# A change to a kernel

A Trainium2 kernel in raw Bass. Each change is traced through the code before it is run; then its result is given, and at the end why.

## The inputs

From the reference program:

~~~python
D_MODEL = 1024
BATCH = 1
SEQ = 256
DEPTH = 1
N_META = 16
CHUNK = 64
N_PAD = CHUNK - N_META
GLA_HEADS = 4
GLA_DK = 128
GLA_DV = 256
GLA_KEY = GLA_HEADS * GLA_DK
GLA_VAL = GLA_HEADS * GLA_DV
GATE_RANK = 16
GATE_TAU = 16.0
SSM_WIDTH = D_MODEL
SSM_GROUP = 16
SSM_GROUPS = SSM_WIDTH // SSM_GROUP
SSM_STATE = 64
D_FF = 4 * D_MODEL
EPS = 1e-6
Q_END = GLA_KEY
K_END = Q_END + GLA_KEY
V_END = K_END + GLA_VAL
R_END = V_END + GLA_VAL
A_END = R_END + GATE_RANK
U_END = A_END + SSM_WIDTH
G1_END = U_END + D_MODEL
IN_WIDTH = G1_END + D_MODEL
MEM_LEN = 256
M_HEADS = 4
M_DV = D_MODEL // 8
M_DQK = M_DV // 2
M_CONV = 4
M_CHUNK = 64
A_HEADS = 8
A_KV_HEADS = 2
A_DH = 64
WINDOW = 128
A_BLOCK = 128
X_HEADS = 4
X_DH = D_MODEL // X_HEADS
P_HEADS = 8
P_NKEYS = 128
P_EXPERTS = P_NKEYS * P_NKEYS
P_KEY_DIM = 128
P_TOPK = 16
P_TOKEN_BLOCK = 128
P_IN = sum(IN_SIZES)
MIX_WIDTH = M_HEADS * M_DV + A_HEADS * A_DH
_drawn_inputs = setup_inputs
def setup_inputs(seed=0):
    out = dict(first_inputs(seed))
    for name, value in second_inputs(seed + 1).items():
        if name != "x":
            out[name + "_2"] = value
    return out
def setup_inputs(seed=0):
    import zlib
    import numpy as np
    out = dict(_drawn_inputs(seed))
    spreads = {}
    factors = {'a_re': 8.0,
     'b_re': 3.515,
     'b_im': 3.522,
     'c_re': 3.534,
     'c_im': 3.562,
     'b_glu': 4.306,
     'g_mix_2': 7.583,
     'conv_b_2': 8.0,
     'b_igate_2': 200.0,
     'g_mhead_2': 8.0,
     'sinks_2': 8.0,
     'g_cross_2': 8.0,
     'g_mem_2': 8.0,
     'g_ffn_2': 8.0,
     'w_pq_2': 6.686,
     'sub_keys1_2': 6.816,
     'sub_keys2_2': 6.85,
     'expert_down_2': 7.399,
     'expert_up_2': 6.68,
     'g_final_2': 23.064}
    for name, (base, spread) in spreads.items():
        noise = np.random.default_rng([zlib.crc32(name.encode()), seed]).standard_normal(out[name].shape)
        drawn = base * np.exp(spread * noise) if base else spread * noise
        out[name] = __import__('jax').numpy.asarray(drawn.astype(out[name].dtype))
    for name, factor in factors.items():
        out[name] = (out[name] * factor).astype(out[name].dtype)
    return out
~~~

## The kernel

This version passes the check below. Parts that the changes do not touch are left out, as marked.

~~~python
from contextlib import ExitStack
import numpy as np
import concourse.bass as bass
from concourse import mybir
F32 = mybir.dt.float32
I32 = mybir.dt.int32
U32 = mybir.dt.uint32
ALU = mybir.AluOpType
ACT = mybir.ActivationFunctionType
AX = mybir.AxisListType
P = 128
D = 1024
KT = D // P
EPS = 1e-6
SEQ, META = 256, 16
T1 = META + SEQ
T2 = SEQ
CW = 256
RING = 4
FF = 4 * D
GH, GDK, GDV, GCH = 4, 128, 256, 64
GSTART = [0] + [META + GCH * i for i in range(SEQ // GCH)]
TOK1 = [(0, META), (META, P), (META + P, P)]
SG, SN, SHG = 64, 64, 16
ST = SG * SN // P
STAB = 4
ARENA = 16672
EARLY, PAIR, LATE = 16, 17, 12
KEYS = EARLY + 16 * PAIR + 44
MH, MQK, MV = 4, 64, 128
AH, AKV, ADH = 8, 2, 64
XH, XD = 4, 256
PH, PK, PTOP, PEXP = 8, 128, 16, 128 * 128
STEPS = [([0, 1, 2, 3], [1, 3]), ([4, 5, 6, 7], [5, 6, 7]), ([8, 9, 10, 11], [9, 11]), ([12, 13, 14, 15], [13, 15])]
STEPS0 = [(rows, []) for rows, _ in STEPS[:3]] + STEPS[3:]
# ... lines 36 to 42 stand in the diff
MAXNEG = -3.0e38
COLS = {}
_n = 0
for _name, _w in [("g_mix_pre", 8), ("g_mix_post", 8), ("g_ffn_pre", 8), ("g_ffn_post", 8), ("b_gate", 4),
                  ("gla_norm_g", 8), ("d_skip", 8), ("b_glu", 16), ("g_mix_2", 8), ("conv_w_2", 16),
                  ("conv_b_2", 4), ("g_mhead_2", 4), ("g_cross_2", 8), ("g_mem_2", 8), ("g_ffn_2", 8),
                  ("b_igate_2", 1), ("b_fgate_2", 1), ("sinks_2", 8)]:
    COLS[_name] = (_n, _w)
    _n += _w
NCOLS = _n
STREAM = [("u", 4), ("qk", 4), ("v", 4), ("r", 4), ("zg", 4), ("zs", 4), ("w_glu", 8), ("w_o_gla", 4),
          ("w_out", 4), ("xk0", 2), ("w_ff1", 16), ("w_ff2", 16), ("xk1", 2), ("xva", 3),
          ("mqk_mo", 4), ("aq_mv", 4), ("w_out_2", 4), ("xvb", 1), ("xq", 4), ("xo", 4), ("pq", 8)]
FIRST = {}
_n = 0
for _name, _w in STREAM:
    FIRST[_name] = _n
    _n += _w
NCHUNK = _n
def layout(x):
    c = np.ascontiguousarray
    w1, w2 = x["w_in"][0], x["w_in_2"][0]
    b = np.cumsum([0, 512, 512, 1024, 1024, 16, 1024, 1024, 1024])
    q, k, v, r, al, u, zg, zs = (w1[:, b[i]:b[i + 1]] for i in range(8))
    b2 = np.cumsum([0, 256, 256, 512, 512, 4, 4, 512, 128, 128])
    mq, mk, mv, mo, mi, mf, aq, ak, av = (w2[:, b2[i]:b2[i + 1]] for i in range(9))
    pair = np.arange(AH).reshape(2, 4).T.reshape(-1)
    aqp = aq.reshape(D, AH, ADH)[:, pair].reshape(D, -1)
    wo2 = x["w_out_2"][0]
    wo2 = np.concatenate([wo2[:512], wo2[512:].reshape(AH, ADH, D)[pair].reshape(-1, D)])
    def chunks(m):
        kk, n = m.shape
        return m.reshape(kk // D, KT, P, n // CW, CW).transpose(3, 0, 2, 1, 4).reshape(-1, P, KT * CW)
    g = {"u": u, "qk": np.concatenate([q, k], 1), "r": r, "zg": zg, "zs": zs, "v": v, "w_glu": x["w_glu"][0],
         "w_o_gla": x["w_o_gla"][0], "w_out": x["w_out"][0], "w_ff1": x["w_ff1"][0], "w_ff2": x["w_ff2"][0],
         "xk0": x["w_xk_2"][0][:, :2 * CW], "xk1": x["w_xk_2"][0][:, 2 * CW:],
         "xva": x["w_xv_2"][0][:, :3 * CW], "xvb": x["w_xv_2"][0][:, 3 * CW:], "mqk_mo": np.concatenate([mq, mk, mo], 1),
         "aq_mv": np.concatenate([aqp, mv], 1), "w_out_2": wo2, "xq": x["w_xq_2"][0], "xo": x["w_xo_2"][0],
         "pq": x["w_pq_2"][0]}
    fm = lambda m: m.reshape(-1, KT, P).transpose(2, 1, 0)
    table = np.zeros((P, NCOLS), np.float32)
    for name, (at, n) in COLS.items():
        v0 = x[name].reshape(-1)
        if name == "conv_w_2":
            table[:, at:at + n] = x[name][0].reshape(4, 4, P).transpose(2, 1, 0).reshape(P, 16)
        elif name in ("b_igate_2", "b_fgate_2"):
            table[0:4, at] = v0
        elif name == "sinks_2":
            table[:, at:at + n] = v0[None, pair]
        else:
            table[:, at:at + n] = v0.reshape(n, P).T
    h = np.concatenate([x["meta_tokens"], x["x"][0]], 0)
    cre, cim = (x[n][0].reshape(ST, 2, SHG, SN) for n in ("c_re", "c_im"))
    def cmat(m):
        o = np.zeros((2, SN, ST, 2, SHG), np.float32)
# ... lines 98 to 106 left out
    out = {
        "xT": fm(h), "w": np.concatenate([chunks(g[n]) for n, _ in STREAM]), "cols": table,
# ... lines 109 to 114 left out
        "g_final": np.broadcast_to(x["g_final_2"][None], (P, D)),
# ... lines 116 to 118 left out
def build(nc, a):
# ... lines 120 to 124 left out
    ring = sb("ring", [P, RING, KT, CW])
    feat = sb("feat", [P, 10, 8, T1])
    H, XN, SQ, UU, YS, QK, RR, ZG, ZS, EX = (feat[:, i] for i in range(10))
    FFH = feat[:, 3:7].rearrange("p s k t -> p (s k) t")[:, :, 0:T2]
    XNB, UUB, YSB, QKB, RRB, ZGB, ZSB, EXB = (s[:, :, META:T1] for s in (XN, UU, YS, QK, RR, ZG, ZS, EX))
    ZSF, YSF = ZS[:, :, 0:T2], YS[:, :, 0:T2]
    VT = sb("VT", [P, 3, D])
# ... lines 132 to 145 left out
    def carve(shape):
        n = int(np.prod(shape))
        v = arena[:, at[0]:at[0] + n]
        at[0] += n
        assert at[0] <= ARENA, at[0]
        if len(shape) == 2:
            v = v.rearrange("p (a b) -> p a b", a=shape[0])
        if len(shape) == 3:
            v = v.rearrange("p (a b c) -> p a b c", a=shape[0], b=shape[1])
        return v
    COS = carve([2 * STAB, T1])
    SIN = carve([2 * STAB, T1])
    BD = [carve([8, P]) for _ in range(2)]
    CM = [carve([ST, 2 * SHG]) for _ in range(3)]
    P1, P2, ZZ = (carve([2, T1]) for _ in range(3))
    WW = [carve([2, T1]) for _ in range(2)]
    R1, R2 = ([carve([2, T1]) for _ in range(4)] for _ in range(2))
    s5_end = at[0]
    SEL = VT[:, 0].rearrange("p (q c) -> p q c", q=8)
    LT = carve([4, ST])
    TURN, PROD = SQ[:, 0:4], SQ[:, 4:8]
    at[0] = 0
    GA, GB, GC, GE, GF, GI, GK = (carve([GH, T1]) for _ in range(7))
# ... lines 169 to 176 left out
    s_w = [sem(f"s_w{j}") for j in range(RING)]
# ... lines 178 to 217 left out
    def root_act(i):
# ... lines 219 to 221 left out
        (nc.scalar.activation(RT[:, 0, 0:T2], psN[:, 0:T2], ACT.Sqrt, bias=epsc[:, 0:1], scale=1.0 / D)
         .then_inc(s_rt, 1))
    def squares_act(j, src):
        nc.scalar.activation(SQ[:, 2 * j:2 * j + 2, 0:T2], src, ACT.Square).then_inc(s_sqp, 1)
    def memory_squares_act():
        nc.scalar.wait_ge(s_mem, 16)
        for half in range(2):
            v = slice(4 * half, 4 * half + 4)
            nc.scalar.activation(SQ[:, v, 0:T2], MEM[:, v], ACT.Square).then_inc(s_sqm, 1)
    def memory_sums_pe():
        for k in range(KT):
            if k % 4 == 0:
                nc.tensor.wait_ge(s_sqm, k // 4 + 1)
            mm = nc.tensor.matmul(psN[:, 0:T2], ones[:, :], SQ[:, k, 0:T2], start=(k == 0), stop=(k == KT - 1))
        mm.then_inc(s_ms, 1)
    def sums_pe(i, j):
# ... lines 238 to 240 left out
        for k in (2 * j, 2 * j + 1):
            mm = nc.tensor.matmul(psN[:, 0:T2], ones[:, :], SQ[:, k, 0:T2], start=(k == 0), stop=(k == KT - 1))
        if j == 3:
            mm.then_inc(s_ms, 1)
    def norm0_act():
        for half in range(2):
            v = slice(4 * half, 4 * half + 4)
            nc.scalar.wait_ge(s_x[half], 16)
            nc.scalar.activation(SQ[:, v], H[:, v], ACT.Square).then_inc(s_sq0, 1)
        nc.scalar.wait_ge(s_ms, 1)
        nc.scalar.activation(RT[:, 0, 0:T1], psN[:, 0:T1], ACT.Sqrt, bias=epsc[:, 0:1], scale=1.0 / D).then_inc(s_rt, 1)
    def norm0_pe():
        for k in range(KT):
            if k % 4 == 0:
                nc.tensor.wait_ge(s_sq0, k // 4 + 1)
            mm = nc.tensor.matmul(psN[:, 0:T1], ones[:, :], SQ[:, k], start=(k == 0), stop=(k == KT - 1))
# ... lines 257 to 293 left out
    def dense_pe(first, n, x, T, hook=None):
        def body(it):
            for j in range(RING):
                slot, b = (first + j) % RING, 2 * ((first + j) % 2)
                nc.tensor.wait_ge(s_w[slot], ((first + j) // RING + it + 1) * 16)
                if first + j >= 2:
                    nc.tensor.wait_ge(s_dev, first + j - 1 + RING * it)
                for m in range(2):
                    for k in range(KT):
                        mm = nc.tensor.matmul(psD[:, b + m, 0:T], ring[:, slot, k, m * P:(m + 1) * P],
# ... lines 304 to 311 left out
    def dense_act(first, n, T, out):
        def body(it):
            for j in range(RING):
                b = 2 * ((first + j) % 2)
                nc.scalar.wait_ge(s_chunk, first + j + 1 + RING * it)
# ... lines 317 to 324 left out
    BR, BI = (s[:, 0:4].rearrange("p k t -> p (k t)")[:, 0:8 * P].rearrange("p (q n) -> p q n", q=8) for s in (ZG, ZS))
# ... lines 326 to 617 left out
    def gla_state_pe(c):
# ... lines 619 to 625 left out
        for h in range(GH):
            mm = nc.tensor.matmul(psB[:, h // 2, (h % 2) * GDV:(h % 2) * GDV + GDV],
                                  KST[r:r + n, g, h, :], VT[r:r + n, g, h * GDV:(h + 1) * GDV],
# ... lines 629 to 653 left out
    def gla_out_pe(g):
# ... lines 655 to 658 left out
        for h in range(GH):
            for m in range(2):
# ... lines 661 to 663 left out
                mm = nc.tensor.matmul(o, VT[0:n, g, vcol:vcol + P], SCT[0:n, g, h, 0:n], start=True,
# ... lines 665 to 671 left out
    def gla_out_act(g):
# ... lines 673 to 677 left out
        nc.scalar.activation(SQ[:, :, t0 - META:t0 - META + n], QK[:, :, t0:t0 + n], ACT.Square).then_inc(s_osq, 1)
# ... lines 679 to 683 left out
    def gla_pe_norm():
        nc.tensor.wait_ge(s_osq, 2)
        for h in range(GH):
            for m in range(2):
                mm = nc.tensor.matmul((psB[:, 0], psB[:, 1], psY, psN)[h][:, 0:T2], ones[:, :], SQ[:, 2 * h + m, 0:T2],
# ... lines 689 to 705 left out
    CALLS = [24 if n == "v" else 16 for n, _ in FILL]
    filled = [0]
    def fill(n):
        for i in range(filled[0], min(filled[0] + n, sum(CALLS))):
# ... lines 710 to 715 left out
            slot = c % RING
            if e == 0:
                nc.tensor.wait_ge(s_w[slot], (c // RING + 1) * 16)
# ... lines 719 to 721 left out
            if name == "v":
# ... lines 723 to 726 left out
                mm = nc.tensor.matmul(psD[0:w, g == 0, (g == 2) * CW:(g == 2) * CW + CW], XN[:, k, t0:t0 + w],
                                      ring[:, slot, k, :], start=(k == 0), stop=(k == KT - 1), skip_group_check=True)
            else:
# ... lines 730 to 733 left out
                mm = nc.tensor.matmul(psD[:, m, 0:x.shape[2]], ring[:, slot, k, m * P:(m + 1) * P], x[:, k],
# ... lines 735 to 740 left out
    def halves(calls):
        n, at_ = 0, 0
        for (name, _), w in zip(FILL, CALLS):
# ... lines 744 to 748 left out
    def drain(upto):
        for i in range(drained[0], upto):
# ... lines 751 to 756 left out
            if name == "v" and m == 0:
                dst, src = VT[:, 1:3, j * CW:(j + 1) * CW], psD[:, 0, :].rearrange("p (g n) -> p g n", g=2)
            elif name == "v":
                dst, src = VT[0:META, 0, j * CW:(j + 1) * CW], psD[0:META, 1, 0:CW]
# ... lines 761 to 765 left out
    def chunk_pe(first, j, x, T, fresh=None, ready=None, clear=None, mid=None):
        c = first + j
        nc.tensor.wait_ge(s_w[c % RING], (c // RING + 1) * 16)
        if c >= 2:
            nc.tensor.wait_ge(s_dev, clear or c - 1)
        for m in range(2):
            for k in range(KT):
# ... lines 773 to 776 left out
                mm = nc.tensor.matmul(psD[:, 2 * (c % 2) + m, 0:T], ring[:, c % RING, k, m * P:(m + 1) * P],
# ... lines 778 to 786 left out
    def glu_half(i):
        c, m = FIRST["w_glu"] + i // 2, i % 2
        if m == 0:
            nc.tensor.wait_ge(s_w[c % RING], (c // RING + 1) * 16)
            nc.tensor.wait_ge(s_dev, c - 1)
        for k in range(KT):
            mm = nc.tensor.matmul(psD[:, 2 * (c % 2) + m, 0:T2], ring[:, c % RING, k, m * P:(m + 1) * P], YSB[:, k],
# ... lines 794 to 805 left out
    def ff2_pe(x, T):
        first = FIRST["w_ff2"]
        for mg in range(4):
            for kg in range(RING):
                c = first + 4 * mg + kg
                nc.tensor.wait_ge(s_w[c % RING], (c // RING + 1) * 16)
# ... lines 812 to 817 left out
                for m in range(2):
                    for k in range(KT):
                        mm = nc.tensor.matmul(psD[:, 2 * (mg % 2) + m, 0:T], ring[:, c % RING, k, m * P:(m + 1) * P],
                                              x[:, KT * kg + k], start=(kg == 0 and k == 0),
                                              stop=(kg == RING - 1 and k == KT - 1), skip_group_check=True)
# ... lines 823 to 833 left out
    XV = YS.rearrange("p k t -> p (k t)")[:, 0:2 * D].rearrange("p (s n) -> p s n", s=2)
    MQKP = QK[:, 0:4, :]
    MO = QK[:, 4:8, 0:T2]
    AQ = RR[:, 0:4, 0:T2]
    MVT = RR[:, 4:8].rearrange("p k t -> p (k t)")[:, 0:2 * 512].rearrange("p (s n) -> p s n", s=2)
    CAT = ZS[:, :, 0:T2]
    QX = EX[:, :, 0:T2]
    OX = QK[:, :, 0:T2]
    DEL = ZG[:, :, 0:T2]
    at[0] = 0
    WKV = carve([KT, CW])
    AK = carve([T2])
    AV = carve([2, P])
    MQK = carve([4, T2])
    NEGC = carve([P])
    MASK3 = carve([3, P])
    ROWS = carve([5, T2])
    SELH = carve([MH, P])
    ACOL = carve([2, MH])
    EXPM = carve([MH, T2])
    DTE = carve([MH, 3 * P])
    PTM = carve([MH, 3 * P])
    HM, RH = (UU.rearrange("p k t -> p (k t)")[:, i * MH * T2:(i + 1) * MH * T2].rearrange("p (h t) -> p h t", h=MH)
              for i in range(2))
    SB = carve([AH, 3 * P])
    MX, NMX, SUM, ESK = (carve([2, AH]) for _ in range(4))
    assert at[0] <= ARENA - KT * T2
    at[0] = 0
    XP = carve([XH, 2, T2])
    XPT = carve([XH, 2, T2])
    XMX, XNM, XSM, XRC = (carve([XH, 2]) for _ in range(4))
    at[0] = 0
    QH = feat[:, 3:5].rearrange("p s k t -> p (s k) t")[:, :, 0:T2]
    SCO = feat[:, 5:7].rearrange("p s k t -> p (s k t)")[:, 0:4096].rearrange("p (t x n) -> p t x n", t=2, x=16)
    XTOK, ACC = (feat[:, i].rearrange("p k t -> p (k t)")[:, 0:2 * D].rearrange("p (t d) -> p t d", t=2)
                       for i in (7, 9))
    SKT = carve([2, PK])
    VAL = carve([2, PTOP])
    IDX = carve([2, PTOP]).bitcast(U32)
    IDF = carve([2, PTOP])
    CS = carve([PTOP, PTOP])
    OH = carve([2, PTOP, PTOP])
    TV = carve([2, PH, PTOP])
    POS = carve([1, PTOP]).bitcast(U32)
    PA = carve([2, PTOP]).bitcast(U32)
    PAF = carve([2, PTOP])
    SELK = carve([2, PTOP])
    EID = carve([2, PH * PTOP]).bitcast(U32)
    IOTA = carve([PTOP])
    IOI = carve([PTOP]).bitcast(I32)
    GT = carve([2, PH, PTOP])
    GM = carve([2 * PH])
    AD = carve([2, PH * PTOP])
    DIAG = carve([NT, P])
    COEF = carve([2, PH * PTOP])
    ACB = VT[:, 2]
# ... lines 890 to 898 stand in the diff
     s_woc) = (sem(n) for n in (
         "s_mem", "s_kv", "s_c2", "s_if", "s_ifl", "s_conv", "s_silu", "s_mrow", "s_acol", "s_acs", "s_rb", "s_em",
         "s_dt", "s_de", "s_ms2", "s_pt", "s_num", "s_hm", "s_hsq", "s_hs", "s_hr", "s_cat", "s_akv", "s_aks",
         "s_ws", "s_wsb", "s_wmx", "s_wex", "s_wpn", "s_wt", "s_wtc", "s_wo_", "s_woc"))
    def tok_pe(first, j, x, mid=None):
        c = first + j
        nc.tensor.wait_ge(s_w[c % RING], (c // RING + 1) * 16)
        nc.tensor.wait_ge(s_dev, c - 1)
        for g in range(2):
            for k in range(KT):
                mm = nc.tensor.matmul(psD[:, 2 * (c % 2) + g, 0:CW], x[:, k, g * P:(g + 1) * P], ring[:, c % RING, k, :],
                                      start=(k == 0), stop=(k == KT - 1))
            if g == 0 and mid:
                mid()
        mm.then_inc(s_chunk, 1)
    def tok_act(first, j, dst):
        c = first + j
        nc.scalar.wait_ge(s_chunk, c + 1)
        (nc.scalar.activation(dst, psD[:, 2 * (c % 2):2 * (c % 2) + 2, 0:CW], ACT.Identity).then_inc(s_dev, 1))
    def pair_act(first, j, dst, func=ACT.Identity):
        c = first + j
        nc.scalar.wait_ge(s_chunk, c + 1)
        (nc.scalar.activation(dst, psD[:, 2 * (c % 2):2 * (c % 2) + 2, 0:T2], func).then_inc(s_dev, 1))
    def small2_pe():
        nc.tensor.wait_ge(s_kv, 16)
        for i in range(2):
            for k in range(KT):
                mm = nc.tensor.matmul(psY[0:MH, i * T2:(i + 1) * T2], wif[:, k, MH * i:MH * i + MH], XN2[:, k],
                                      start=(k == 0), stop=(k == KT - 1))
        mm.then_inc(s_if, 1)
        for k in range(KT):
            mm = nc.tensor.matmul(psB[:, 0, 0:T2], WKV[:, k, 0:P], XN2[:, k], start=(k == 0), stop=(k == KT - 1))
        for g in range(2):
            for k in range(KT):
                mm = nc.tensor.matmul(psB[:, 1, g * P:(g + 1) * P], XN2[:, k, g * P:(g + 1) * P], WKV[:, k, P:2 * P],
                                      start=(k == 0), stop=(k == KT - 1))
        mm.then_inc(s_akv, 1)
    def small2_act(link):
        nc.scalar.wait_ge(s_if, 1)
        r = ROWS[0:MH]
        nc.scalar.activation(r[:, 3], psY[0:MH, 0:T2], ACT.Identity, bias=col("b_igate_2", 0)[0:MH])
        link(nc.scalar.activation(r[:, 4], psY[0:MH, T2:2 * T2], ACT.Identity, bias=col("b_fgate_2", 0)[0:MH]))
        link(nc.scalar.activation(r[:, 0], r[:, 4], ACT.Abs))
        link(nc.scalar.activation(r[:, 0], r[:, 0], ACT.Exp, scale=-1.0))
        nc.scalar.activation(r[:, 0], r[:, 0], ACT.Ln, bias=1.0).then_inc(s_ifl, 1)
        nc.scalar.wait_ge(s_akv, 1)
        nc.scalar.activation(AK, psB[:, 0, 0:T2], ACT.Identity)
        nc.scalar.activation(AV[:, :, :], psB[:, 1, 0:2 * P].rearrange("p (g n) -> p g n", g=2),
                             ACT.Identity).then_inc(s_aks, 1)
    def conv_dve(link):
        for i in range(4):
            for k in range(4):
                x = MQKP[:, k, i:i + T2]
                if i == 0:
# ... lines 953 to 1035 left out
    def mnorm_act():
        nc.scalar.wait_ge(s_hm, MH)
        nc.scalar.activation(SQ[:, 0:MH, 0:T2], HM[:, :, :], ACT.Square).then_inc(s_hsq, 1)
# ... lines 1039 to 1041 left out
    def mnorm_pe():
        nc.tensor.wait_ge(s_hsq, 1)
        for h in range(MH):
            mm = nc.tensor.matmul(psB[:, h // 2, (h % 2) * T2:(h % 2) * T2 + T2], ones[:, :], SQ[:, h, 0:T2],
# ... lines 1046 to 1150 left out
            nc.tensor.wait_ge(s_xtc, h + 1)
            for m in range(2):
                for s in range(2):
                    mm = nc.tensor.matmul(RB[h][:, m * T2:(m + 1) * T2], XV[:, s, h * XD + m * P:h * XD + (m + 1) * P],
                                          XPT[:, h, s], start=(s == 0), stop=(s == 1))
            mm.then_inc(s_xo, 1)
    def cross_dve(link):
        sc = float(XD) ** -0.5
        for h in range(XH):
            nc.vector.wait_ge(s_xs, h + 1)
            link(nc.vector.tensor_reduce(XMX[:, h], RB[h][:, :].rearrange("p (t s) -> p t s", t=2), AX.X, ALU.max))
            nc.vector.tensor_scalar(XNM[:, h], XMX[:, h], -sc, None, ALU.mult).then_inc(s_xmx, 1)
        for h in range(XH):
            nc.vector.wait_ge(s_xex, h + 1)
            link(nc.vector.reciprocal(XRC[:, h], XSM[:, h]))
            for t in range(2):
                ins = nc.vector.tensor_scalar(XP[:, h, t], XP[:, h, t], XRC[:, h, t:t + 1], None, ALU.mult)
            ins.then_inc(s_xpn, 1)
        for h in range(XH):
            nc.vector.wait_ge(s_xt, h + 1)
            nc.vector.tensor_copy(XPT[:, h].rearrange("p s t -> p (s t)"), WB[h]).then_inc(s_xtc, 1)
    def cross_act():
        sc = float(XD) ** -0.5
        for h in range(XH):
            nc.scalar.wait_ge(s_xmx, h + 1)
            for t in range(2):
                ins = nc.scalar.activation(XP[:, h, t], RB[h][:, t * T2:(t + 1) * T2], ACT.Exp, bias=XNM[:, h, t:t + 1],
                                           scale=sc, accum_out=XSM[:, h, t:t + 1])
            ins.then_inc(s_xex, 1)
        for h in range(XH):
            nc.scalar.wait_ge(s_xo, h + 1)
            (nc.scalar.activation(OX[:, 2 * h:2 * h + 2], RB[h][:, :].rearrange("p (m t) -> p m t", m=2), ACT.Identity)
             .then_inc(s_xoc, 1))
    (s_sk, s_ps, s_psc, s_tt, s_ttc, s_eid, s_gate, s_io, s_gel, s_coef, s_usev, s_uset, s_diag, s_fin, s_fsq, s_frt) = (
        sem(n) for n in (
            "s_sk", "s_ps", "s_psc", "s_tt", "s_ttc", "s_eid", "s_gate", "s_io", "s_gel", "s_coef", "s_usev",
            "s_uset", "s_diag", "s_fin", "s_fsq", "s_frt"))
    s_gb = [sem(f"s_gb{j}") for j in range(PTOP)]
    s_qh, s_qe, s_psa = sem("s_qh"), sem("s_qe"), sem("s_psa")
    def steps(g):
        return STEPS0 if g == 0 else STEPS1 if g == 2 * PH - 1 else STEPS
    NDOT, NUP, NTURN, NCOEF = {}, {}, {}, {}
    vrows = trows = 0
    for _g in range(2 * PH):
        for _q, (_rows, _turned) in enumerate(steps(_g)):
            for _i in _rows:
                vrows += 1
                NDOT[_g, _i] = vrows
            for _i in _rows:
                if _i in _turned:
                    trows += 1
                    NTURN[_g, _i] = trows
                else:
                    vrows += 1
# ... lines 1205 to 1215 stand in the diff
        sums = ((psY, psN), (psB[:, 0], psB[:, 1]))
        def first_query():
            c = FIRST["pq"]
            nc.tensor.wait_ge(s_w[c % RING], (c // RING + 1) * 16)
            nc.tensor.wait_ge(s_dev, c - 1)
            def score(x):
                for t in range(2):
                    mm = nc.tensor.matmul(psB[:, x, t * PK:(t + 1) * PK], QH[:, x, t * P:(t + 1) * P], SKT[:, x],
                                          start=True, stop=True)
                mm.then_inc(s_ps, 1)
            for m in range(2):
                for k in range(KT):
                    if m == 0:
                        nc.tensor.wait_ge(s_xn, KT * 5 + k + 1)
                    mm = nc.tensor.matmul(psD[:, 2 * (c % 2) + m, 0:T2], ring[:, c % RING, k, m * P:(m + 1) * P],
                                          XN2[:, k], start=(k == 0), stop=(k == KT - 1))
                    if m == 0 and k == KT - 1:
                        mm.then_inc(s_qh, 1)
                    if m == 1 and k == 3:
                        nc.tensor.wait_ge(s_qe, 1)
                        score(0)
            mm.then_inc(s_chunk, 1)
            nc.tensor.wait_ge(s_dev, c + 1)
            score(1)
            turn(0)
        def turn(h):
            for half in range(2):
                if h:
                    nc.tensor.wait_ge(s_ttc, half + 1)
                for k in range(4):
                    mm = nc.tensor.transpose((psY, psN)[half][:, k * P:(k + 1) * P],
                                             XN2[:, 4 * half + k, h * P:(h + 1) * P], ident[:, :])
                mm.then_inc(s_tt, 1)
        def queries(h):
            chunk_pe(FIRST["pq"], h, XN2, T2)
            if h == 1:
                turn(1)
            nc.tensor.wait_ge(s_psc, max(h - 1, 1))
            nc.tensor.wait_ge(s_dev, FIRST["pq"] + h + 1)
            for t in range(2):
                for x in range(2):
                    mm = nc.tensor.matmul(psB[:, h % 2, (2 * t + x) * PK:(2 * t + x + 1) * PK],
                                          QH[:, 2 * h + x, t * P:(t + 1) * P], SKT[:, x], start=True, stop=True)
            mm.then_inc(s_ps, 1)
        def residual(t):
            for half in range(2):
                for k in range(4):
                    nc.tensor.matmul(sums[t][half][:, k * P:(k + 1) * P], H2[:, 4 * half + k, t * P:(t + 1) * P],
                                     ident[:, :], start=False, stop=True, skip_group_check=True)
        def weigh(t, g, fixed=1, first=False):
            for _, turned in steps(fixed):
                for i in turned:
                    nc.tensor.wait_ge(s_diag, NTURN[fixed, i] if g is None else NTURN[1, i] + NT * (g - 1))
                    for half in range(2):
                        row = GPAIR[pair(fixed, i)][:, D + 512 * half:D + 512 * half + 512]
                        mm = nc.tensor.matmul(sums[t][half][:, 0:512], DIAG[:, SLOT[i]], row, start=first, stop=True,
                                              skip_group_check=True)
                    first = False
                    mm.then_inc(s_uset, 1)
        nc.tensor.wait_ge(s_sk, 48)
        first_query()
        for h in range(1, PH):
            queries(h)
        nc.tensor.wait_ge(s_ttc, 4)
        weigh(0, None, 0, first=True)
        residual(0)
        with nc.tensor.Fori(1, PH, 1) as g:
            weigh(0, g)
        nc.tensor.wait_ge(s_psc, PH)
        weigh(1, None, PH, first=True)
        residual(1)
        with nc.tensor.Fori(PH + 1, 2 * PH - 1, 1) as g:
            weigh(1, g)
        weigh(1, None, 2 * PH - 1)
    def peer_act(link):
        def turned(h):
            for half in range(2):
                nc.scalar.wait_ge(s_tt, 2 * h + half + 1)
                (nc.scalar.activation(XTOK[:, h, 512 * half:512 * half + 512], (psY, psN)[half][:, :], ACT.Identity)
                 .then_inc(s_ttc, 1))
        c = FIRST["pq"]
        for x in range(2):
            if x == 0:
                nc.scalar.wait_ge(s_qh, 1)
            else:
                nc.scalar.wait_ge(s_chunk, c + 1)
            (nc.scalar.activation(QH[:, x], psD[:, 2 * (c % 2) + x, 0:T2], ACT.Identity)
             .then_inc(s_dev if x else s_qe, 1))
            nc.scalar.wait_ge(s_ps, x + 1)
            (nc.scalar.activation(SCO[:, :, x], psB[:, x, 0:2 * PK].rearrange("p (t n) -> p t n", t=2), ACT.Identity)
             .then_inc(s_psc if x else s_psa, 1))
        turned(0)
        for h in range(1, PH):
            pair_act(FIRST["pq"], h, QH[:, 2 * h:2 * h + 2])
            if h == 1:
                turned(1)
# ... lines 1312 to 1319 stand in the diff
                if g == PH and q == 0:
                    root(0)
        nc.scalar.activation(FS[:, 1, 3:4], epsc[:, 0:1], ACT.Sqrt)
        root(1)
    lastturn = {}
    def coefficients(g, q):
        t, h = g // PH, g % PH
        rows, turned = steps(g)[q]
        if q == 0:
            nc.scalar.wait_ge(s_eid, g + 1)
            nc.scalar.activation(GT[:, t, h], GT[:, t, h], ACT.Exp, accum_out=GM[:, g:g + 1])
        nc.scalar.wait_ge(s_usev, NDOT[g, rows[-1]])
        v = AD[:, t, PTOP * h + rows[0]:PTOP * h + rows[-1] + 1]
        nc.scalar.activation(v, v, ACT.Gelu).then_inc(s_gel, 1)
        if turned:
            nc.scalar.wait_ge(s_coef, NCOEF[g, q])
        for i in turned:
            k, c = SLOT[i], PTOP * h + i
            if k in lastturn:
                nc.scalar.wait_ge(s_uset, lastturn[k])
            lastturn[k] = NTURN[g, i]
            nc.scalar.activation(DIAG[:, k], ident[:, :], ACT.Identity, scale=COEF[:, t, c:c + 1]).then_inc(s_diag, 1)
    def root(t):
        if t:
            nc.scalar.wait_ge(s_usev, NUP[2 * PH - 1, PTOP - 1])
        else:
            nc.scalar.wait_ge(s_fin, 1)
        nc.scalar.activation(XTOK[:, t], ACC[:, t], ACT.Square, accum_out=FS[:, t, 0:1]).then_inc(s_fsq, 1)
        nc.scalar.wait_ge(s_fsq, t + 1)
        (nc.scalar.activation(FS[:, t, 1:2], FS[:, t, 0:1], ACT.Sqrt, bias=epsc[:, 0:1], scale=1.0 / D)
         .then_inc(s_frt, 1))
    def top8(vals, idx, src, n, link):
        v = nc.vector
        for r in range(n):
            ins = v.max(vals[:, r, 0:8], src[:, r])
        link(ins)
        for r in range(n):
            v.max_index(idx[:, r, 0:8], vals[:, r, 0:8], src[:, r])
        for r in range(n):
            ins = v.match_replace(src[:, r], vals[:, r, 0:8], src[:, r], MAXNEG)
        link(ins)
    def next8(vals, idx, src, n, link):
        v = nc.vector
        for r in range(n):
            ins = v.max(vals[:, r, 8:16], src[:, r])
        link(ins)
        for r in range(n):
            ins = v.max_index(idx[:, r, 8:16], vals[:, r, 8:16], src[:, r])
        link(ins)
    def route_dve(g, part, link):
        t, h = g // PH, g % PH
        tt = nc.vector.tensor_tensor
        src = SCO[:, t, 2 * h:2 * h + 2]
        sums = CS.rearrange("p a b -> p (a b)").unsqueeze(1)
        tv = TV[:, t, h:h + 1]
        if part == 0:
            for r in ((0, 1), (1, 2)) if g == 0 else ((0, 2),):
                r = slice(*r)
                if t == 0:
                    nc.vector.wait_ge(*((s_psa, 1) if r.stop == 1 else (s_psc, h + 1)))
                top8(VAL[:, r], IDX[:, r], src[:, r], r.stop - r.start, link)
                next8(VAL[:, r], IDX[:, r], src[:, r], r.stop - r.start, link)
        if part == 1:
            nc.vector.tensor_copy(IDF[:, :, :], IDX)
            link(tt(CS, VAL[:, 0].unsqueeze(2).to_broadcast([P, PTOP, PTOP]),
                    VAL[:, 1].unsqueeze(1).to_broadcast([P, PTOP, PTOP]), ALU.add))
            top8(tv, POS, sums, 1, link)
        if part == 2:
            next8(tv, POS, sums, 1, link)
            tt(GT[:, t, h], tv[:, 0], tv[:, 0, 0:1].to_broadcast([P, PTOP]), ALU.subtract)
            nc.vector.tensor_scalar(PA[:, 0], POS[:, 0], 4, None, ALU.logical_shift_right)
            link(nc.vector.tensor_scalar(PA[:, 1], POS[:, 0], 15, None, ALU.bitwise_and))
            link(nc.vector.tensor_copy(PAF[:, :, :], PA))
        if part == 3:
            oh = OH.rearrange("p c k j -> p (c k) j")
            wide = [P, 2 * PTOP, PTOP]
            if g == 0:
                nc.vector.wait_ge(s_io, 2)
            link(tt(oh, PAF.rearrange("p c k -> p (c k)").unsqueeze(2).to_broadcast(wide),
                    IOTA.unsqueeze(1).to_broadcast(wide), ALU.is_equal))
            link(tt(OH, OH, IDF.unsqueeze(2).to_broadcast([P, 2, PTOP, PTOP]), ALU.mult))
            link(nc.vector.tensor_reduce(SELK.rearrange("p c k -> p (c k)"), oh, AX.X, ALU.add))
# ... lines 1402 to 1420 stand in the diff
                 .then_inc(s_gb[b], 16))
    def down_dve(g, q):
        t, h = g // PH, g % PH
        for i in steps(g)[q][0]:
            b = pair(g, i)
            row = GPAIR[b][:, 0:D]
            c = PTOP * h + i
            nc.vector.wait_ge(s_gb[b], 16 * filled_pair(g, i))
            (nc.vector.tensor_tensor_reduce(row, row, XTOK[:, t], 1.0, 0.0, ALU.mult, ALU.add, AD[:, t, c:c + 1])
             .then_inc(s_usev, 1))
    def coef_dve(g, q, link):
        t, h = g // PH, g % PH
        rows = steps(g)[q][0]
        nc.vector.wait_ge(s_gel, NCOEF[g, q])
        if q == 0:
            link(nc.vector.reciprocal(GM[:, g:g + 1], GM[:, g:g + 1]))
        c = slice(PTOP * h + rows[0], PTOP * h + rows[-1] + 1)
        ins = nc.vector.scalar_tensor_tensor(out=COEF[:, t, c], in0=AD[:, t, c], scalar=GM[:, g:g + 1],
                                             in1=GT[:, t, h, rows[0]:rows[-1] + 1], op0=ALU.mult, op1=ALU.mult)
        ins.then_inc(s_coef, 1)
        nc.vector.wait_ge(s_coef, NCOEF[g, q])
    turns, begun = [0], set()
    def up_dve(g, q):
        t, h = g // PH, g % PH
        rows, turned = steps(g)[q]
        own = [i for i in rows if i not in turned]
# ... lines 1447 to 1453 stand in the diff
                nc.vector.wait_ge(s_usev, NUP[g, own[n - (1 if closed else 2)]])
            if (t, acc is ACB) not in begun:
                begun.add((t, acc is ACB))
                ins = nc.vector.tensor_scalar(acc, row, COEF[:, t, c:c + 1], None, ALU.mult)
            else:
                ins = nc.vector.scalar_tensor_tensor(out=acc, in0=row, scalar=COEF[:, t, c:c + 1], in1=acc,
                                                     op0=ALU.mult, op1=ALU.add)
            ins.then_inc(s_usev, 1)
    def peer_dve(link):
        dve = nc.vector
        def both(g, q):
            dve.wait_ge(s_usev, max(n for (x, i), n in NUP.items() if x == g and i <= steps(g)[q][0][-1]))
            link(dve.tensor_tensor(ACC[:, g // PH], ACC[:, g // PH], ACB, ALU.add))
        def close(t):
            dve.wait_ge(s_uset, max(n for (g, _), n in NTURN.items() if g // PH == t))
            for half, ps in enumerate((psY[:, :], psN[:, :]) if t == 0 else (psB[:, 0], psB[:, 1])):
                v = ACC[:, t, 512 * half:512 * half + 512]
                ins = dve.tensor_tensor(v, v, ps, ALU.add)
            if t:
                link(ins)
            else:
                ins.then_inc(s_fin, 1)
        def scale(t):
            dve.wait_ge(s_frt, t + 1)
            link(dve.reciprocal(FS[:, t, 2:3], FS[:, t, 1:2]))
            dve.wait_ge(s_sk, 48)
            for half in range(2):
                v = slice(512 * half, 512 * half + 512)
                dve.scalar_tensor_tensor(out=ACC[:, t, v], in0=ACC[:, t, v], scalar=FS[:, t, 2:3], in1=GFIN[:, v],
                                         op0=ALU.mult, op1=ALU.mult).then_inc(s_done, 1)
        for g in range(2):
            for part in range(4):
                route_dve(g, part, link)
        for g in range(2 * PH):
            for q in range(len(steps(g))):
                if g % PH == 0 and q == 0:
                    dve.wait_ge(s_ttc, 2 * (g // PH) + 2)
                down_dve(g, q)
                if g + 2 < 2 * PH:
                    route_dve(g + 2, q, link)
                if g == 2 * PH - 1 and q == 3:
                    close(1)
                coef_dve(g, q, link)
                up_dve(g, q)
                if g == PH and q == 0:
# ... lines 1499 to 1505 stand in the diff
    def finish(sp):
        for t in range(2):
            for half in range(2):
                v = slice(512 * half, 512 * half + 512)
                sp.wait_ge(s_done, 2 * t + half + 1)
                sp.dma_start(a["out"][t * P:(t + 1) * P, v], ACC[:, t, v]).then_inc(s_out, 16)
        sp.wait_ge(s_out, 64)
    s_done = sem("s_done")
    @block.sync
    def _(sp):
        for i in range(2):
            sp.dma_start(H[:, 4 * i:4 * i + 4], a["xT"][:, 4 * i:4 * i + 4]).then_inc(s_x[i], 16)
        sp.dma_start(cols[:, :], a["cols"]).then_inc(s_cols, 16)
        w = a["w"]
        def load(j, c):
            sp.dma_start(ring[:, j].rearrange("p k n -> p (k n)"),
                         w[bass.ds(c, 1)].rearrange("a p n -> p (a n)") if not isinstance(c, int) else w[c]
                         ).then_inc(s_w[j], 16)
        for j in range(RING):
            load(j, j)
        with sp.Fori(1, NCHUNK // RING, 1) as it:
            for j in range(RING):
                sp.wait_ge(s_chunk, RING * it + (j + 1 - RING))
                load(j, RING * it + j)
        finish(sp)
    @block.gpsimd
    def _(pool):
        g = nc.gpsimd
        n = [0]
        def link(ins):
            n[0] += 1
            ins.then_inc(s_p, 1)
            pool.wait_ge(s_p, n[0])
        g.memset(ones[:, :], 1.0)
        g.memset(epsc[:, :], EPS)
        g.memset(rmask[:, :], 1.0)
        g.memset(ident[:, :], 0.0)
        link(g.memset(SEL, 0.0))
        rm = rmask[:, :].rearrange("p (h t) -> p h t", h=GH)
        for t in GSTART:
            g.memset(rm[:, :, t:t + 1], 0.0)
        g.affine_select(out=ident[:, :], in_=ident[:, :], compare_op=ALU.not_equal, fill=1.0, base=0,
                        pattern=[[-1, P]], channel_multiplier=1)
        v = SEL[0:ST].rearrange("p q (r c) -> p q r c", r=4)
        g.affine_select(out=v, in_=v, compare_op=ALU.not_equal, fill=1.0, base=0,
                        pattern=[[-4, 8], [-1, 4], [0, 32]], channel_multiplier=1)
        link(g.affine_select(out=cmask[:, :], in_=ones[:, :], compare_op=ALU.is_ge, fill=0.0, base=0,
                             pattern=[[1, P]], channel_multiplier=-1))
        g.memset(cmask[0:GCH, GCH:P], 0.0).then_inc(s_const, 1)
        g.iota(TIME[:, :].bitcast(I32), pattern=[[1, T1]], base=-(T1 // 2), channel_multiplier=0).then_inc(s_time, 1)
        pool.wait_ge(s_time, 1)
        g.tensor_copy(TIME[:, :], TIME[:, :].bitcast(I32)).then_inc(s_time, 1)
        pool.wait_ge(s_s5c, 32)
        flat2 = lambda v: v.rearrange("p j h -> p (j h)")
# ... lines 1560 to 1584 left out
        g.iota(IOI, pattern=[[1, PTOP]], base=0, channel_multiplier=0).then_inc(s_io, 1)
# ... lines 1586 to 1589 left out
    def _(act):
# ... lines 1591 to 1647 left out
        for j in range(3, 2 * RING):
# ... lines 1649 to 1651 left out
        for j in range(RING):
# ... lines 1653 to 1713 left out
    def _(dve):
# ... lines 1715 to 1734 left out
        for j in range(RING):
# ... lines 1736 to 1742 left out
        def square(it):
            for j in range(RING):
# ... lines 1745 to 1767 left out
    def _(pe):
# ... lines 1769 to 1801 left out
        fill(sum(CALLS) - filled[0])
# ... lines 1803 to 1814 left out
        for j in range(1, RING):
# ... lines 1816 to 1827 left out
        dense_pe(FIRST["w_ff1"] + RING, 3, XN2, T2)
# ... lines 1829 to 1869 left out
def kernel(**inputs):
# ... lines 1871 to 1877 left out
    args["out"] = nc.dram_tensor("out_0", (SEQ, D), F32, kind="ExternalOutput").ap()
    build(nc, args)
    r = run_bass_kernel_spmd(nc, [{"in_" + k: v for k, v in ins.items()}], core_ids=[0])
    return r.results[0]["out_0"].reshape(1, SEQ, D)
~~~

## The check

Each version is built for the chip and then run in the instruction-level simulator with its race detector on. The run must end, and the outputs must be finite and agree with the reference within bounds. A version can fail by a data race, a semaphore race, a deadlock, NaN or inf, wrong values, a read of memory that it has not written, or a refusal by the build. The simulator fills memory that was never written with NaN and refuses most reads of bytes that still belong to an earlier tile.

## Change 1, to the kernel above

~~~diff
--- before.py
+++ after.py
@@ -36,7 +36,7 @@
 STEPS1 = STEPS[:3] + [([12, 13], []), ([14, 15], [])]
 SLOT = {i: k for k, i in enumerate(i for _, turned in STEPS for i in turned)}
 NT = len(SLOT)
-SOON = 9
+SOON = [2, 3, 4, 12, 13, 14, 15, 0, 1]
 MQK_SCALE = MQK ** -0.5
 MAGIC = 1.5 * 2.0 ** 23
 NEG = -1.0e30
@@ -890,9 +890,9 @@
     GFIN = rmask[:, 0:D]
     FS = carve([2, 4])
     slot = lambda v: v.rearrange("p k t -> p (k t)")[:, 0:2 * D]
-    GPAIR = [carve([2 * D]) for _ in range(6)] + [VT[:, 0:2].rearrange("p a d -> p (a d)"), slot(SQ), slot(ZS)]
-    assert len(GPAIR) == SOON
-    GPAIR += [slot(feat[:, i]) for i in (1, 3, 4)] + [slot(ring[:, j]) for j in range(RING)]
+    soon = [carve([2 * D]) for _ in range(6)] + [VT[:, 0:2].rearrange("p a d -> p (a d)"), slot(SQ), slot(ZS)]
+    late = [slot(feat[:, i]) for i in (1, 3, 4)] + [slot(ring[:, j]) for j in range(RING)]
+    GPAIR = [soon[SOON.index(i)] if i in SOON else late.pop(0) for i in range(PTOP)]
     assert len(GPAIR) == PTOP
     (s_mem, s_kv, s_c2, s_if, s_ifl, s_conv, s_silu, s_mrow, s_acol, s_acs, s_rb, s_em, s_dt, s_de, s_ms2, s_pt,
      s_num, s_hm, s_hsq, s_hs, s_hr, s_cat, s_akv, s_aks, s_ws, s_wsb, s_wmx, s_wex, s_wpn, s_wt, s_wtc, s_wo_,
@@ -1205,11 +1205,11 @@
                     NUP[_g, _i] = vrows
             NCOEF[_g, _q] = len(NCOEF) + 1
     def pair(g, i):
-        return i % SOON if g == 0 else i
+        return SOON[i % len(SOON)] if g == 0 else i
     def filled_pair(g, i):
         if g == 0:
-            return i // SOON + 1
-        return g + sum(j % SOON == i for j in range(PTOP))
+            return i // len(SOON) + 1
+        return g + sum(pair(0, j) == i for j in range(PTOP))
     def used(g, i):
         return (s_usev, NUP[g, i]) if (g, i) in NUP else (s_uset, NTURN[g, i])
     def peer_pe():
@@ -1312,8 +1312,8 @@
             nc.scalar.wait_ge(s_ps, h + 2)
             (nc.scalar.activation(SCO[:, :, 2 * h:2 * h + 2], psB[:, h % 2].rearrange("p (t x n) -> p t x n", t=2, x=2),
                                   ACT.Identity).then_inc(s_psc, 1))
-            if h in (3, 5, 6, 7):
-                coefficients(0, (3, 5, 6, 7).index(h))
+            if h in (2, 4, 5, 7):
+                coefficients(0, (2, 4, 5, 7).index(h))
         for g in range(1, 2 * PH):
             for q in range(len(steps(g))):
                 coefficients(g, q)
@@ -1402,19 +1402,17 @@
             (nc.vector.scalar_tensor_tensor(out=EID[:, t, h * PTOP:(h + 1) * PTOP], in0=SELK[:, 0], scalar=float(PK),
                                             in1=SELK[:, 1], op0=ALU.mult, op1=ALU.add).then_inc(s_eid, 1))
     def gathers_pool():
+        last = {}
         for g in range(2 * PH):
             t, h = g // PH, g % PH
             nc.gpsimd.wait_ge(s_eid, g + 1)
             for i in range(PTOP):
                 b = pair(g, i)
-                if g == 0 and i >= SOON:
-                    nc.gpsimd.wait_ge(*used(0, i - SOON))
-                if g == 1 and i < SOON:
-                    nc.gpsimd.wait_ge(*used(0, i + SOON if i + SOON < PTOP else i))
-                if g == 1 and i == SOON:
+                if b in last:
+                    nc.gpsimd.wait_ge(*used(*last[b]))
+                elif g:
                     nc.gpsimd.wait_ge(s_ps, PH + 1)
-                if g > 1:
-                    nc.gpsimd.wait_ge(*used(g - 1, i))
+                last[b] = g, i
                 c = h * PTOP + i
                 (nc.gpsimd.indirect_dma_start(GPAIR[b], None, a["expert"],
                                               bass.IndirectOffsetOnAxis(ap=EID[:, t, c:c + 1], axis=0))
@@ -1447,7 +1445,7 @@
         for n, i in enumerate(own):
             k = turns[0]
             turns[0] += 1
-            closed = g == 2 * PH - 1 and q >= 3
+            closed = g == 2 * PH - 1 and q >= 2
             acc = (ACC[:, t], ACB)[0 if closed else k % 2]
             row, c = GPAIR[pair(g, i)][:, D:2 * D], PTOP * h + i
             if n >= 2 or closed and n:
@@ -1499,7 +1497,7 @@
                     close(0)
                 if g == PH and q == 1:
                     scale(0)
-                if g == PH - 1 and q == 3 or g == 2 * PH - 1 and q == 2:
+                if g == PH - 1 and q == 3 or g == 2 * PH - 1 and q == 1:
                     both(g, q)
         scale(1)
     s_out = sem("s_out")
~~~

### Trace

1. The diff, in order.
 - `SOON` changes from 9 to the list `[2, 3, 4, 12, 13, 14, 15, 0, 1]`.
 - `GPAIR` keeps its physical buffers but indexes them through `SOON`; indices 5 to 11 take `late` (feat 1, 3, 4 and ring 0 to 3).
 - `pair` and `filled_pair` follow the list; they select the semaphores `s_gb[b]` and their counts.
 - `peer_act` calls `coefficients(0, q)` at h = 2, 4, 5, 7 instead of 3, 5, 6, 7.
 - `gathers_pool` takes its waits from a dict `last`; these touch `s_usev`, `s_uset`, `s_ps`.
 - `up_dve` sets `closed` in group 15 from q = 2.
 - `peer_dve` calls `both(15, q)` at q = 1 instead of 2; this touches `ACC`, `ACB`.

2. Buffers. Group 0 rows 0 to 8 go to indices 2, 3, 4, 12, 13, 14, 15, 0, 1, which are carve 0 to 5, VT, SQ, ZS. Rows 9 to 15 go to 2, 3, 4, 12, 13, 14, 15. `late` has 3 + 4 = 7 entries for indices 5 to 11, so `pop(0)` never runs dry and the length is 16. Carved space does not change.

3. Fill counts. Index 2 gets group 0 rows 0 and 9, waited at 16 and 32. In group 1, `filled_pair(1, 2)` = 1 + 2 = 3, its third fill. Index 0 gets only row 7, so group 1 waits for 2 fills. Index 5 gets none, so group 1 waits for 1. In group 15 these are 17, 16 and 15 fills. The counts agree with the issued gathers.

4. Can a gather overwrite a live row? For (0, 9), `last[2]` is (0, 0), so it waits for `NUP[0, 0]`. For (1, 0) it waits on (0, 7); for (1, 4) on (0, 11). For (1, 13) `used(0, 13)` is `s_uset`, since 13 is turned in group 0. Its PE read follows DIAG, which follows COEF and the dot product on that row. Later groups wait on (g-1, i). Closed.

5. Are the late buffers free? In group 1, index 5 (XN's slot), 6 and 7 (QH's bytes) and 8 to 11 (ring) are not in `last`, so `elif g:` waits for `s_ps` at 9. Two `score` increments and seven from `queries` make 9, so the last query matmuls over XN2, ring and QH have finished. Group 0 uses only the soon buffers, the same nine as earlier. Closed.

6. Does moving `coefficients(0, 0)` to h = 2 close a cycle? DVE runs `down_dve(0, 0)`, then `route_dve(2, 0)`, which waits for `s_psc` at 3. ACT gives 1 in the first query, 2 at h = 1 and 3 at h = 2, and that increment precedes `coefficients(0, 0)`. ACT then waits for `s_eid` 1 and `NDOT[0, 3]`, both before the DVE route. `route_dve(2, 1..3)` has no PE wait. At h = 4, 5 and 7 DVE can reach the needed dots: gathers 9 to 11 need ups of step 0, and gathers 12 to 15 need ups of rows 3 to 6. At q = 3 ACT increments `s_gel` before waiting on `s_coef`. `route_dve(3, 0)` in group 1 needs 4, given at h = 3. The pool's `s_ps` 9 needs `pair_act` at h = 7, which depends on no group 1 row. No cycle.

7. PE reads `GPAIR[pair(fixed, i)]`. With `fixed` = 0, rows 13 and 15 map to 13 and 15; later groups map to i. DIAG slots and NTURN counts are unaltered. Closed.

8. Accumulators in group 15. `STEPS1` gives steps [0-3], [4-7], [8-11], [12, 13], [14, 15]. `both(15, 1)` waits for the largest NUP with i <= 7, adds ACB into `ACC[:, 1]`, and the `link` waits for that add. For q = 2, own = [8, 10] and `closed` is true, so both use ACC. Row 10 has n = 1 and waits for `NUP[15, 8]`. Nothing in `up_dve` waits for row 10's own write afterwards.

9. Who reads ACC next? After step 2 neither call of `both` applies, so DVE enters q = 3: `down_dve(15, 3)`, no route because g + 2 = 17, then `if g == 2 * PH - 1 and q == 3: close(1)`. `close(1)` reads and writes `ACC[:, 1]` through `dve.tensor_tensor(v, v, ps, ALU.add)`. This comes before `coef_dve(15, 3)`.

10. Does any wait between cover row 10's increment? `down_dve(15, 3)` waits only on `s_gb[12]` and `s_gb[13]`. Those gathers waited on `used(14, 12)` and `used(14, 13)`, an earlier group. `close(1)` waits for `s_uset` at `NTURN[15, 11]`. That PE matmul waited on `s_diag`; ACT's DIAG write waited on `s_coef` at `NCOEF[15, 2]`, raised by `coef_dve(15, 2)`, before `up_dve(15, 2)`. The chain ends before `NUP[15, 10]`.

11. Could queue order close it? The two dot products of rows 12 and 13 stand between, but they touch neither ACC nor a wait on row 10. The Trainium skill page "VectorE: DVE Perf Modes" says the drain is not a visibility fence and that a same-engine read after write needs ordering, although it measured one intervening DVE operation as removing staleness. So silicon might give right numbers, but no semaphore orders this pair. The code's own rule is strict: with alternating accumulators `up_dve` waits on `own[n - 2]` even with another instruction between.

12. The other closed steps. The `s_gel` wait in `coef_dve(15, 3)` follows ACT's wait on `NDOT[15, 13]`, a count above `NUP[15, 10]`, but it stands after `close(1)`. From q = 3 to q = 4 the same kind of chain covers row 13's up before row 14's. Before the diff, `both(15, 2)` stood between step 2 and `close(1)`: it waited for all ups through i = 11 and was itself linked. Moving it to q = 1 removes that wait.

13. Weighing. Buffer renaming, fill counts, gather waits and the earlier coefficients all close. The remaining fault is on every schedule: the write of `ACC[:, 1]` by row 10 in `up_dve(15, 2)` and its read and rewrite in `close(1)` have no semaphore between them. The race detector is expected to report it; values could still come out right, so a data race is the forecast.

Verdict before the run: it fails with a data race (chance of passing: 7 in 100).

### Result

The version failed with a data race.

~~~text
RaceCondition: Single-core race (core 0)
READ(feat) without proper synchronization with prior op WRITE(feat) which is DVE instruction #1680, but this READ is only synchronized with DVE instructions through #1679.
Prior Instruction I-5201 : DVE TensorScalarPtr wait:S[s_usev]>=368 out=[dt.float32@feat_set+20608:[[21760, 128], [1, 1024]]] in=[dt.float32@ring_set+5120:[[8192, 128], [1, 1024]], dt.float32@arena_set+3706:[[16672, 128], [1, 1]], dt.float32@feat_set+20608:[[21760, 128], [1, 1024]]] op0=AluOpType.mult reverse0=False op1=AluOpType.add reverse1=False apply_transpose=False is_tensor_scalar_addr=False is_scalar_tensor_tensor=True is_tensor_tensor_scan=False negate_second_output=False  update:S[s_usev]++1
Current Instruction I-5207 : DVE TensorTensor wait:S[s_uset]>=135 out=[dt.float32@feat_set+20608:[[21760, 128], [1, 512]]] in=[dt.float32@feat_set+20608:[[21760, 128], [1, 512]], dt.float32@psB_set:[[1024, 128], [1, 512]]] op=AluOpType.add 
~~~

## Trying a fix

Trace steps 8 to 10 found it. I-5201 is row 10's `up_dve(15, 2)` write, waiting for `NUP[15, 8]` = 368; I-5207 is `close(1)`, waiting only for `s_uset` 135. The repair must wait for `NUP[15, 10]` = 369 before `close(1)`.

~~~diff
--- before.py
+++ after.py
@@ -1491,4 +1491,5 @@
                     route_dve(g + 2, q, link)
                 if g == 2 * PH - 1 and q == 3:
+                    dve.wait_ge(s_usev, max(n for (x, i), n in NUP.items() if x == g and i < steps(g)[q][0][0]))
                     close(1)
                 coef_dve(g, q, link)
~~~

The added wait evaluates to 369, row 10's own increment, so `close(1)` reads `ACC[:, 1]` after that write. It cannot deadlock: every counted increment comes from earlier DVE work. The dots of rows 12 and 13 raise the count further, but are later on the same engine. After `close(1)`, its `link`, the waits of `up_dve` for `NUP[15, 12]` and `NUP[15, 14]` and the `s_gel` wait of the last step order the remaining updates. Little else follows that could hide a second fault. Chance of passing: 93 in 100.

The patched version passed the check.

The run confirms that a wait for row 10's update orders `close(1)`; the patched version was not run on a chip. It cures the fault: the `max` gives exactly 369, so no later dot product is waited for. `both(15, 1)` and the other changes stay, and only the unsafe freedom to issue `close(1)` before that update completes is given up. No other printed place needs mending.

## Why change 1 failed

The deciding rule, stated by the message, is that DVE queue order is not synchronization. Before the change `both(15, 2)` waited for row 10's update and linked its own add; moving it to q = 1 removed that protection.

On a chip, not run: the Trainium skill page "VectorE: DVE Perf Modes" measured that one intervening DVE op removes the staleness, and two 1024-element dot products stand here, so harm is unlikely.

The trace in hindsight. The forecast before the run was right, by the real cause; steps 9 and 10 decided it, and they hold.

Step 8 is false in "Nothing in `up_dve` waits for row 10's own write afterwards". Row 13 in `up_dve(15, 3)` waits for `NUP[15, 12]` = 372, which exceeds 369, but only after `close(1)`. The finding stands.

The result settles step 11's question whether the checker accepts queue order with two dots between: it does not. The patched version's pass agrees with steps 3 to 7, where fills, gather waits and the earlier `coefficients` closed. No deciding step rested on left-out lines.

To carry over. When a combining step that also waited for earlier accumulations is moved earlier, list every later write to the accumulator and find the completion wait that covers the last one before the next reader, even on the same Vector queue.
